# A change to a kernel

A Trainium2 kernel in Tile. Each change is traced through the code before it is run; then its result is given, and at the end why.

## The inputs

From the reference program:

~~~python
D_MODEL = 2048
BATCH = 1
SEQ = 512
DEPTH = 1
MEM_LEN = 256
ML_HEADS = 4
ML_QK = 256
ML_V = 512
ML_CHUNK = 64
CONV_W = 4
ML_QK_W = ML_HEADS * ML_QK
ML_V_W = ML_HEADS * ML_V
FOX_HEADS = 16
FOX_HD = 128
FOX_W = FOX_HEADS * FOX_HD
Q_BLOCK = 128
X_HEADS = 4
X_HD = D_MODEL // X_HEADS
PEER_HEADS = 8
N_KEYS = 128
N_EXPERTS = N_KEYS * N_KEYS
PEER_DK = 256
PEER_TOPK = 16
PEER_TOK_BLOCK = 128
LN_EPS = 1e-5
DN_ALPHA = (2 * DEPTH) ** 0.25
DN_BETA = (8 * DEPTH) ** -0.25
SPLIT_SIZES = (ML_QK_W, ML_QK_W, ML_V_W, ML_V_W, ML_HEADS, ML_HEADS,
               FOX_W, FOX_W, FOX_W, FOX_HEADS, D_MODEL, D_MODEL)
IN_PROJ_W = sum(SPLIT_SIZES)
kernel_name = 'hybrid_mlstm_fox_peer_deepnorm'
F32 = jnp.float32
_drawn_inputs = setup_inputs
def setup_inputs(seed: int = 0) -> dict:
    key = jax.random.key(seed)
    ks = jax.random.split(key, 24)
    nrm = lambda k, shape, s: jax.random.normal(k, shape, F32) * s
    dinv = D_MODEL ** -0.5
    gate_b = jnp.stack([nrm(ks[5], (DEPTH, ML_HEADS), 0.1),
                        jnp.linspace(3.0, 6.0, ML_HEADS)[None, :] + nrm(ks[6], (DEPTH, ML_HEADS), 0.1)], axis=1)
    return {
        'x': jax.random.normal(ks[0], (BATCH, SEQ, D_MODEL), F32),
        'mem': jax.random.normal(ks[1], (BATCH, MEM_LEN, D_MODEL), F32),
        'w_in': nrm(ks[2], (DEPTH, D_MODEL, IN_PROJ_W), dinv),
        'ml_conv_w': nrm(ks[3], (DEPTH, CONV_W, 2 * ML_QK_W), CONV_W ** -0.5),
        'ml_conv_b': nrm(ks[4], (DEPTH, 2 * ML_QK_W), 0.02),
        'ml_gate_b': gate_b,
        'ml_norm_w': 1.0 + nrm(ks[7], (DEPTH, ML_V_W), 0.02),
        'fox_f_b': jnp.linspace(1.0, 4.0, FOX_HEADS)[None, :] + nrm(ks[8], (DEPTH, FOX_HEADS), 0.1),
        'w_branch_ml': nrm(ks[9], (DEPTH, ML_V_W, D_MODEL), ML_V_W ** -0.5 * DN_BETA),
        'w_branch_fox': nrm(ks[10], (DEPTH, FOX_W, D_MODEL), FOX_W ** -0.5 * DN_BETA),
        'w_out': nrm(ks[11], (DEPTH, D_MODEL, D_MODEL), dinv * DN_BETA),
        'w_xq': nrm(ks[12], (DEPTH, D_MODEL, D_MODEL), dinv),
        'w_xkv': nrm(ks[13], (DEPTH, D_MODEL, 2 * D_MODEL), dinv),
        'w_xo': nrm(ks[14], (DEPTH, D_MODEL, D_MODEL), dinv * DN_BETA),
        'peer_wq': nrm(ks[15], (DEPTH, D_MODEL, PEER_HEADS * PEER_DK), dinv),
        'peer_sub_keys': nrm(ks[16], (DEPTH, PEER_HEADS, 2, N_KEYS, PEER_DK // 2), (PEER_DK // 2) ** -0.5),
        'peer_u': nrm(ks[17], (DEPTH, N_EXPERTS, D_MODEL), dinv),
        'peer_v': nrm(ks[18], (DEPTH, N_EXPERTS, D_MODEL), DN_BETA * PEER_HEADS ** -0.5),
        'ln_w': 1.0 + nrm(ks[19], (DEPTH, 3, D_MODEL), 0.02),
        'ln_b': nrm(ks[20], (DEPTH, 3, D_MODEL), 0.02),
    }
def setup_inputs(seed=0):
    import zlib
    import numpy as np
    out = dict(_drawn_inputs(seed))
    spreads = {}
    factors = {'ml_conv_b': 8.0, 'ml_norm_w': 8.0}
    for name, (base, spread) in spreads.items():
        noise = np.random.default_rng([zlib.crc32(name.encode()), seed]).standard_normal(out[name].shape)
        drawn = base * np.exp(spread * noise) if base else spread * noise
        out[name] = __import__('jax').numpy.asarray(drawn.astype(out[name].dtype))
    for name, factor in factors.items():
        out[name] = (out[name] * factor).astype(out[name].dtype)
    return out
~~~

## The kernel

This version passes the check below. Parts that the changes do not touch are left out, as marked.

~~~python
import math
from contextlib import ExitStack
import numpy as np
import concourse.bass as bass
import concourse.tile as tile
from concourse import mybir
from concourse.masks import make_identity
F32 = mybir.dt.float32
F32R = mybir.dt.float32r
BF16 = mybir.dt.bfloat16
I32 = mybir.dt.int32
U32 = mybir.dt.uint32
# ... lines 13 to 17 left out
P = 128
# ... lines 19 to 36 left out
J = 16
# ... lines 38 to 41 left out
def build(tc, I, out):
    nc = tc.nc
    NC_ = PKEYS
    with ExitStack() as ctx:
        cp = ctx.enter_context(tc.tile_pool(name="const", bufs=1))
        dp = ctx.enter_context(tc.tile_pool(name="scratch", bufs=1, space=DRAM))
        ps = ctx.enter_context(tc.tile_pool(name="ps", bufs=1, space=PSUM))
        wp = ctx.enter_context(tc.tile_pool(name="w", bufs=1))
        cnt, turn = [0], [0]
        def nm(s):
            cnt[0] += 1
            return f"{s}_{cnt[0]}"
        def pool(name, side=None):
            return tc.tile_pool(name=name, bufs=1, reuse_waits="tile", side=side)
        def shift(name, n, side=None):
            p = ExitStack()
            p.enter_context(pool(name, side)).tile([P, n // 4], F32, tag="shift", name=nm("shift"))
            return p
        ctx.enter_context(shift("base", 224, "right"))
        def mm_bank():
            return ps.tile([P, 512], F32, tag="mm", bufs=5, name=nm("mm"))
        def sm_bank():
            turn[0] = (turn[0] + 1) % 3
            if turn[0] == 2:
                return ps.tile([P, 512], F32, tag="s1", bufs=1, name=nm("sm"))
            return ps.tile([P, 512], F32, tag="s2", bufs=2, name=nm("sm"))
        def pair(pool, tag, bufs, n=512):
            h = pool.tile([P, n], F32R, tag=tag, bufs=bufs, name=nm(tag + "h"))
            l = pool.tile([P, n], F32R, tag=tag, bufs=bufs, name=nm(tag + "l"))
            return h, l
        def parts(a, b, n):
            return [(a[:, i:i + n], b[:, i:i + n]) for i in range(0, 512, n)]
        def drain(g):
            for _ in g:
                pass
        def mix(a, b, n):
            live = True
            for i, _ in enumerate(a):
                if live and int((i + 1) / n) > int(i / n):
                    live = next(b, 0) is None
        def after(i, j):
            tc.add_manual_dep(i.ins, j.ins.name, mybir.DependencyInfo(
                mybir.DependencyClass.NoSync, mybir.DependencyReason.DATA), reason="order")
        def pace(i, j):
            tc.add_manual_dep(i.ins, j.ins.name, mybir.DependencyInfo(
                mybir.DependencyClass.Sync, mybir.DependencyReason.DATA), reason="pace")
        ident = cp.tile([P, P], F32, tag="ident", name="ident")
        make_identity(nc, ident)
        warm = mm_bank()
        for i in range(40):
            nc.tensor.transpose(warm[:, :P], ident, ident)
        identb = cp.tile([P, P], BF16, tag="identb", name="identb")
        nc.vector.tensor_copy(identb, ident)
        caus = cp.tile([P, P], F32, tag="caus", name="caus")
        nc.gpsimd.memset(caus, 1.0)
        nc.gpsimd.affine_select(out=caus, in_=caus, pattern=[[1, P]], compare_op=ALU.is_ge,
                                fill=0.0, base=0, channel_multiplier=-1)
        maskb = cp.tile([P, P], BF16, tag="maskb", name="maskb")
        nc.gpsimd.memset(maskb, 0.0)
        nc.gpsimd.affine_select(out=maskb, in_=maskb, pattern=[[-1, P]], compare_op=ALU.is_ge,
                                fill=NEG, base=0, channel_multiplier=1)
        ones = cp.tile([P, 1], F32, tag="ones", name="ones")
        nc.vector.memset(ones, 1.0)
        tail = cp.tile([P, 16, 3], F32, tag="tail", name="tail")
        iota = cp.tile([P, P], F32, tag="iota", name="iota")
        ei = [cp.tile([P, P], I32, tag=f"ei{t}", name=f"ei{t}") for t in range(2)]
        nc.gpsimd.iota(ei[0], pattern=[[1, P]], base=0, channel_multiplier=0)
        nc.vector.tensor_copy(iota, ei[0])
        def const_in(name, shape):
            t = cp.tile(shape, F32, tag=name, name="c_" + name)
            nc.gpsimd.dma_start(t, I[name])
            return t
        gbias = const_in("gate_b", [68, 1])
        convw = const_in("conv_w", [P, 16, 4])
        convb = const_in("conv_b", [P, 16])
        normw = const_in("norm_w", [P, 16])
        lnwT = const_in("ln_wT", [P, 3, 16])
        lnbT = const_in("ln_bT", [P, 3, 16])
        cols = cp.tile([P, 2, TB, 4], F32, tag="cols", name="cols")
        gg = [cp.tile([P, P], F32, tag=f"gg{t}", name=f"gg{t}") for t in range(2)]
        ticks = []
        raws = {"n": 0, "pools": [wp], "idle": 0}
        def split(hi, lo, src):
            nc.scalar.copy(hi, src)
            return nc.vector.tensor_sub(lo, src, hi.bitcast(F32))
        def load_raw(src, n=2048):
            raws["n"] += 1
            raws["idle"] = raws["idle"] + 1 if jobs and state["done"] >= len(jobs) else 0
            if raws["idle"] > 6 and raws["n"] % 2:
                raw = rows_tile("raw")
# ... lines 132 to 138 stand in the diff
                raws["order"] = (raws["order"][0] - 1, i) if raws["order"][0] > 1 else None
            return raw
        put = []
        ring = {"n": 0, "tiles": [wp.tile([P, 4096], F32R, tag="ring", name="ring0")]}
        def add_ring(p):
            ring["tiles"].append(p.tile([P, 4096], F32R, tag="ring", name=nm("ring")))
        def shares(raw, cost, hold=None):
            wide = len(ring["tiles"]) > 1
            for i in range(1 if wide else 2):
                ring["n"] += 1
                if wide:
                    t = ring["tiles"][ring["n"] % len(ring["tiles"])]
                    hi, lo, src = t[:, 0:2048], t[:, 2048:4096], raw
                else:
                    t, o = ring["tiles"][0], (ring["n"] % 2) * 1024
                    hi, lo = t[:, o:o + 1024], t[:, 2048 + o:3072 + o]
                    src = raw[:, i * 1024:(i + 1) * 1024]
                for c in range(0, 2048 if wide else 1024, 1024):
                    x = nc.scalar.copy(hi[:, c:c + 1024], src[:, c:c + 1024])
                    if hold is not None:
                        after(x, hold)
# ... lines 160 to 165 stand in the diff
                    f(s, cost * (2 if wide else 1))
                yield (hi, lo, 0, 2048) if wide else (hi, lo, i * 1024, 1024)
        def aps(src):
            return src if isinstance(src, list) else [src[i] for i in range(src.shape[0])]
        def group_ws(src, X, nb, evac):
            src = aps(src)
            n = nb * P
            per = 2 if nb == 2 else 1
            banks = [mm_bank() for _ in range(4 // per)]
            last = 4 * len(src) - 1
            first = {}
            def mm(s, w, x, start=False, stop=False):
                o = banks[s // per][:, (s % per) * n:(s % per + 1) * n]
                i = nc.tensor.matmul(o, w, x, start=start and s % per == 0, stop=stop and s % per == per - 1)
                if s not in first:
                    first[s] = i
                    if s % per:
                        after(i, first[s - 1])
            for kt, ap in enumerate(src):
                raw = load_raw(ap)
                for wh, wl, o, w in shares(raw, nb):
                    for kk in range(w // 512):
                        k = 4 * kt + o // 512 + kk
                        xh, xl = X[k]
                        for s in range(4):
                            c = slice(kk * 512 + s * P, kk * 512 + (s + 1) * P)
                            mm(s, wh[:, c], xh, start=k == 0)
                            mm(s, wh[:, c], xl)
                    for kk in range(w // 512):
                        k = 4 * kt + o // 512 + kk
                        xh, xl = X[k]
                        for s in range(4):
                            c = slice(kk * 512 + s * P, kk * 512 + (s + 1) * P)
                            mm(s, wl[:, c], xh, stop=k == last)
                if kt < len(src) - 1:
                    yield
            for b in range(4 // per):
                evac(b, banks[b][:, :per * n])
            yield
        def group_as(src, X, nb, evac):
            src = aps(src)
            banks = [mm_bank() for _ in range(nb)]
            last = 4 * len(src) - 1
            for kt, ap in enumerate(src):
                raw = load_raw(ap)
                for wh, wl, o, w in shares(raw, nb):
                    for kk in range(w // 512):
                        k = 4 * kt + o // 512 + kk
                        xh, xl = X[k]
                        c = slice(kk * 512, (kk + 1) * 512)
                        for t in range(nb):
                            tt = slice(t * P, (t + 1) * P)
                            nc.tensor.matmul(banks[t], xh[:, tt], wh[:, c], start=k == 0, stop=False)
                            nc.tensor.matmul(banks[t], xl[:, tt], wh[:, c], start=False, stop=False)
                    for kk in range(w // 512):
                        k = 4 * kt + o // 512 + kk
                        xh, xl = X[k]
                        c = slice(kk * 512, (kk + 1) * 512)
                        for t in range(nb):
                            tt = slice(t * P, (t + 1) * P)
                            nc.tensor.matmul(banks[t], xh[:, tt], wl[:, c], start=False, stop=k == last)
                if kt < len(src) - 1:
                    yield
            for t in range(nb):
                evac(t, banks[t])
            yield
        def turn4(src):
            bank = sm_bank()
            for s in range(4):
                nc.tensor.transpose(bank[:, s * P:(s + 1) * P], src[:, s * P:(s + 1) * P], ident)
# ... lines 236 to 259 left out
        wi = I["w_in"]
        r0s = ExitStack()
        r0 = r0s.enter_context(pool("r0"))
# ... lines 263 to 265 left out
        def gates_stage(gp):
            gw = gp.tile([P, 16, 68], F32, tag="graw", name="gw")
            nc.sync.dma_start(gw, I["gate_w"])
            gwh = gp.tile([P, 16, 68], F32R, tag="gwh", name="gwh")
            gwl = gp.tile([P, 16, 68], F32R, tag="gwl", name="gwl")
            split(gwh, gwl, gw)
# ... lines 272 to 276 left out
            raw = load_raw(I["x0T"])
            for q in range(4):
                a, b = pr0()
                split(a, b, raw[:, q * 512:(q + 1) * 512])
# ... lines 281 to 283 left out
            for i in range(4):
                raw = load_raw(I["x1T"][i], 1536)
                for q in range(4):
                    a, b = pair(gp, "gx", 4, 384)
                    split(a, b, raw[:, q * 384:(q + 1) * 384])
# ... lines 289 to 315 left out
            for tb in range(TB):
                for w, src in enumerate((gi, m)):
                    o = (w * TB + tb) * 4
                    nc.tensor.transpose(pt[:, o:o + 4], src[s4, tb * P:(tb + 1) * P], ident[s4, 32:36])
# ... lines 320 to 343 left out
        def ml0(mp, hT, m0):
            def mt(tag, bufs, n=512):
                return mp.tile([P, n], F32, tag=tag, bufs=bufs, name=nm(tag))
            for h in range(ML_H):
                box = {}
                def ev_qk(t, b, h=h, box=box):
# ... lines 350 to 352 left out
                    pre = mp.tile([P, 4, P + 4], F32, tag="pre", bufs=2, name=nm("pre"))
                    nc.vector.memset(pre[:, :, 0:4], 0.0)
                    nc.scalar.copy(pre[:, :, 4:], bank.rearrange("p (s c) -> p s c", s=4))
                    q = mt("qk", 2)
                    for i in range(2):
                        nc.vector.tensor_copy(tail[:, 8 * i + 2 * h:8 * i + 2 * h + 2], pre[:, 2 * i:2 * i + 2, P + 1:])
                        for s in range(2):
                            c = 2 * i + s
                            conv(q[:, c * P:(c + 1) * P], pre[:, c], 8 * i + 2 * h + s)
# ... lines 362 to 399 left out
            for g in range(4):
# ... lines 401 to 404 left out
                def ev_b(t, b, box=box):
                    nc.vector.tensor_mul(box["g"], box["g"], b)
                    m0.append(box["g"])
                yield from group_as(wi[12 + g], X0, 1, ev_g)
                yield from group_as(I["w_br_ml"][g], hT, 1, ev_b)
        def fx0(fp, yT, m0, G):
            def ft(tag, bufs, n=512):
                return fp.tile([P, n], F32, tag=tag, bufs=bufs, name=nm(tag))
            for qd in range(4):
# ... lines 414 to 437 left out
                for s in range(4):
                    sl = slice(s * P, (s + 1) * P)
                    i = nc.tensor.matmul(bank[:, sl], box["q"][:, sl], box["k"][:, sl], start=True, stop=False)
                    if j is not None:
                        after(i, j)
                    j = nc.tensor.matmul(bank[:, sl], identb, maskb, start=False, stop=True)
                    after(j, i)
# ... lines 445 to 461 left out
                split(a, l, bank)
                yT.extend(parts(a, l, P))
            sg = []
            def ev_g(t, b):
                sg.append(ft("sg", 4))
# ... lines 467 to 469 left out
            def ev_b(t, b):
# ... lines 471 to 475 left out
                split(a, l, bank)
                G.extend(parts(a, l, P))
            for g in range(4):
                yield from group_as(I["w_br_fx"][g], yT, 1, ev_b)
# ... lines 480 to 486 left out
        def ml1(mp, X, hpool, hT):
# ... lines 488 to 490 left out
            for h in range(ML_H):
                qk = {}
                def ev_qk(s, b, h=h, qk=qk):
                    j = 8 * (s // 2) + 2 * h + s % 2
                    t = mt("pre", 3, n + 4)
# ... lines 496 to 516 left out
                for sb in range(TB):
# ... lines 518 to 524 left out
                    pts.append((p, q0))
# ... lines 526 to 541 left out
                for c in range(4):
# ... lines 543 to 550 left out
                    hT.append((a, b))
            for g in range(4):
# ... lines 553 to 556 left out
                for i, _ in enumerate(group_ws(I["w_br_ml"][g], hT, 3, ev_b)):
                    yield
                    if i == 1:
                        for q in range(4):
                            sg.append(mt("qk", 6, n))
                            nc.sync.dma_start(sg[q], sgd[g * 4 + q])
        def fx1(X, ypool, yT, galloc, G):
            n = 384
            with pool("fxa", side="right") as fp:
# ... lines 566 to 573 left out
                def fox_head(h, q, k, kp, vs, off):
# ... lines 575 to 577 left out
                    for t in range(3):
# ... lines 579 to 584 left out
                        after(j, i)
# ... lines 586 to 594 left out
                        pr.append(p)
                    pts = []
                    for kb in range(TB):
# ... lines 598 to 607 left out
                        pts.append(w)
# ... lines 609 to 613 left out
                    split(a, l, bank[:, :n])
                    yT.append((a, l))
# ... lines 616 to 638 left out
            with pool("fxg", side="right") as gp:
# ... lines 640 to 648 left out
                for g in range(4):
                    def ev_b(s, b, g=g):
# ... lines 651 to 656 left out
                        split(a, l, t)
                        G.append((a, l))
                    yield from group_ws(I["w_br_fx"][g], yT, 3, ev_b)
        class Ends:
# ... lines 661 to 665 left out
            def residual(self, X_, W, first):
                nb, r = self.nb, self.r
                self.sts = self.xp.tile([P, 2, 32], F32, tag="sts", bufs=3, name=nm("rst"))
                for g in range(4):
                    def ev(t, b, g=g):
                        if first:
                            xr = self.t("f", 3)
                            rows = slice((self.b0 + t) * P, (self.b0 + t + 1) * P)
                            self.ld.dma_start(xr, I["x"][rows, g * 512:(g + 1) * 512])
                            r[t][g] = self.rp.tile([P, 512], F32, tag="r", bufs=4 * nb, name=nm("r"))
                        else:
                            xr = r[t][g]
                        nc.vector.scalar_tensor_tensor(r[t][g], xr, ALPHA, b, op0=ALU.mult, op1=ALU.add)
                        nc.vector.bn_stats(self.sts[:, t, 6 * g:6 * g + 6], r[t][g])
                    yield from group_as(W[g], X_, nb, ev)
            def norm(self, i, o, alloc, dst, mid=None):
# ... lines 682 to 686 left out
                last = nc.vector.scalar_tensor_tensor(v[3], v[0], -1.0, v[2], op0=ALU.mult, op1=ALU.mult)
                if mid:
                    mid(last)
                cpb = 4 // nb
                w = nb * P
                for g in range(4):
# ... lines 693 to 700 left out
                    for cc in range(nb):
# ... lines 702 to 715 left out
                                nc.vector.tensor_scalar(f[:, sl], bank[:, sl], lw_, lb_, op0=ALU.mult, op1=ALU.add)
                        a, l = alloc()
                        if a.shape[1] == 512:
                            split(a, l, f)
                            o.extend(parts(a, l, w))
                        else:
                            av = a.rearrange("p (s c) -> p s c", s=2)[:, :, 0:w]
                            split(av, l.rearrange("p (s c) -> p s c", s=2), f.rearrange("p (s c) -> p s c", s=2))
                            o.extend((av[:, i], l[:, i * w:(i + 1) * w]) for i in range(2))
                        fs.append(f)
                    for t in range(nb):
                        bank = sm_bank()
                        for c in range(4):
                            q = (c % cpb) * w + t * P
                            nc.tensor.transpose(bank[:, c * P:(c + 1) * P], fs[c // cpb][:, q:q + P], ident)
                        nc.scalar.copy(r[t][g], bank)
                        if dst:
                            self.st.dma_start(x2d[self.b0 + t, :, g], r[t][g])
            def attend(self, X1, alloc, PT):
                nb = self.nb
                for hp in range(2):
                    got = {}
                    def ev(t, bank, got=got):
                        p = self.t("p", 2)
                        st = self.xp.tile([P, 6], F32, tag="xst", bufs=4, name=nm("xst"))
                        bv = bank.rearrange("p (h m) -> p h m", h=2)
                        nc.vector.tensor_reduce(out=st[:, 0:2], in_=bv, axis=AX.X, op=ALU.max, negate=True)
                        for h in range(2):
                            sl = slice(h * MEM, (h + 1) * MEM)
                            nc.scalar.activation(p[:, sl], bank[:, sl], AF.Exp, bias=st[:, h:h + 1],
                                                 accum_out=st[:, 2 + h:3 + h])
                        nc.vector.reciprocal(st[:, 4:6], st[:, 2:4])
                        for h in range(2):
                            sl = slice(h * MEM, (h + 1) * MEM)
                            if self.b0:
                                nc.scalar.activation(p[:, sl], p[:, sl], AF.Copy, scale=st[:, 4 + h:5 + h])
                            else:
                                nc.vector.tensor_scalar(p[:, sl], p[:, sl], st[:, 4 + h:5 + h], None, op0=ALU.mult)
                        got[t] = p
                    yield from group_as([Ad[hp, i].rearrange("p a b c -> p (a b c)") for i in range(4)], X1, nb, ev)
                    cpb, w = 4 // nb, nb * P
                    for b in range(nb):
                        bank = sm_bank()
                        for c in range(cpb):
                            s = cpb * b + c
                            for t in range(nb):
                                nc.tensor.transpose(bank[:, c * w + t * P:c * w + (t + 1) * P],
                                                    got[t][:, s * P:(s + 1) * P], ident)
                        a, l = alloc()
                        split(a, l, bank)
                        PT.extend(parts(a, l, w))
        Bv = [[Bd[g, i].rearrange("p a c -> p (a c)") for i in range(2)] for g in range(4)]
        def mem_stage(xp, MT):
            for h in range(X_H):
                KT = []
                def ev_k(b, bank, KT=KT):
                    a, l = pair(xp, "kv", 8)
                    nc.scalar.activation(a, bank, AF.Copy, scale=X_D ** -0.5)
                    nc.vector.scalar_tensor_tensor(l, bank, X_D ** -0.5, a.bitcast(F32),
                                                   op0=ALU.mult, op1=ALU.subtract)
                    KT.extend(parts(a, l, MEM))
                yield from group_ws(I["w_xkv"][h], MT, 2, ev_k)
                for g in range(4):
                    def ev_a(b, bank, g=g, h=h):
                        t = xp.tile([P, 512], F32, tag="mo", bufs=3, name=nm("mo"))
                        nc.scalar.copy(t, bank)
                        nc.gpsimd.dma_start(Ad[h // 2, g, :, 2 * b:2 * b + 2, h % 2],
                                            t.rearrange("p (s c) -> p s c", s=2))
                    yield from group_ws([I["w_xqT"][g, h]], KT, 2, ev_a)
            for h in range(X_H):
# ... lines 786 to 792 stand in the diff
                    def ev_b(m, bank, g=g, h=h):
                        t = xp.tile([P, 512], F32, tag="mo", bufs=3, name=nm("mo"))
                        nc.scalar.copy(t, bank)
                        j = 2 * h + m
                        nc.gpsimd.dma_start(Bd[g, j // 4, :, j % 4], t)
                    yield from group_as([I["w_xo"][g, h]], VT, 2, ev_b)
        class Choice:
            def __init__(self, pl, tp, nb, lean=False):
                self.tp, self.nb, self.lean, self.gate = tp, nb, lean, None
                self.sel = {n: [pl.tile([P, P], F32, tag=f"{n}{t}", name=nm(f"sel_{n}{t}")) for t in range(nb)]
                            for n in ("i0", "i1")}
                self.gates = pl.tile([P, nb, P], F32, tag="g2", name=nm("sel_g"))
                self.sel["g"] = [self.gates[:, t] for t in range(nb)]
            def top16(self, vals, n, v, ix):
                i = nc.vector.max(out=v[:, 0:8], in_=vals)
                if self.gate is not None:
                    after(i, self.gate)
                nc.vector.max_index(out=ix[:, 0:8], in_max=v[:, 0:8], in_values=vals)
                m = self.tp.tile([P, P], F32, tag="rep", bufs=2, name=nm("rep"))
                nc.vector.match_replace(out=m[:, :n], in_to_replace=v[:, 0:8], in_values=vals, imm_value=-3.4e38)
                nc.vector.max(out=v[:, 8:16], in_=m[:, :n])
                nc.vector.max_index(out=ix[:, 8:16], in_max=v[:, 8:16], in_values=m[:, :n])
            def select(self, t, h0, sc):
                sel = self.sel
                def w(tag, shape, dt=F32, bufs=2):
                    return self.tp.tile([P] + list(shape), dt, tag=tag, bufs=bufs, name=nm(tag))
                v, ix = w("v", [4, 16]), w("ix", [4, 16], U32)
                for j in range(4):
                    self.top16(sc[:, j * P:(j + 1) * P], P, v[:, j], ix[:, j])
                ixf = w("ixf", [4, 16])
                nc.vector.tensor_copy(ixf, ix)
                cand = w("cand", [2, 112], bufs=1)
                vv = v.rearrange("p (h q) k -> p h q k", q=2)
                ii = ixf.rearrange("p (h q) k -> p h q k", q=2)
                full = [P, 2, 16, 16]
                for o, i0, n, m in ((0, 0, 4, 16), (64, 4, 12, 4)):
                    nc.vector.tensor_tensor(cand[:, :, o:o + n * m].rearrange("p h (a b) -> p h a b", a=n),
                                            vv[:, :, 0, i0:i0 + n].unsqueeze(3).to_broadcast([P, 2, n, m]),
                                            vv[:, :, 1, 0:m].unsqueeze(2).to_broadcast([P, 2, n, m]), op=ALU.add)
                b, pos = w("b", [2, 16]), w("pos", [3, 2, 16], U32)
                for j in range(2):
                    self.top16(cand[:, j], 112, b[:, j], pos[:, 0, j])
                for q, n in ((1, 4), (2, 2)):
                    nc.vector.tensor_scalar(pos[:, q], pos[:, 0], n, None, op0=ALU.logical_shift_right)
                pp = w("pp", [3, 2, 16])
                nc.vector.tensor_copy(pp, pos)
                pf = w("pf", [2, 2, 16])
                nc.vector.scalar_tensor_tensor(pf[:, 0], pp[:, 2], 12.0, pp[:, 1], op0=ALU.subtract, op1=ALU.max)
                nc.vector.tensor_scalar(pp[:, 2], pf[:, 0], 4.0, 48.0, op0=ALU.mult, op1=ALU.add)
                nc.vector.scalar_tensor_tensor(pp[:, 2], pf[:, 0], 16.0, pp[:, 2], op0=ALU.mult, op1=ALU.min)
                nc.vector.tensor_sub(pf[:, 1], pp[:, 0], pp[:, 2])
                it = iota[:, 0:16].unsqueeze(1).unsqueeze(1).to_broadcast(full)
                sl = slice(h0 * 16, h0 * 16 + 32)
                for q, n in ((0, "i0"), (1, "i1")):
                    eq = w("eq", [2, 16, 16], bufs=1)
                    nc.vector.tensor_tensor(eq, pf[:, q].unsqueeze(3).to_broadcast(full), it, op=ALU.is_equal)
                    nc.vector.tensor_mul(eq, eq, ii[:, :, q].unsqueeze(2).to_broadcast(full))
                    nc.vector.tensor_reduce(out=sel[n][t][:, sl].rearrange("p (h k) -> p h k", h=2), in_=eq,
                                            axis=AX.X, op=ALU.add)
                nc.vector.tensor_tensor(sel["g"][t][:, sl].rearrange("p (h k) -> p h k", h=2), b,
                                        b[:, :, 0:1].to_broadcast([P, 2, 16]), op=ALU.subtract)
            def soften(self):
                nb = self.nb
                e = self.gates.rearrange("p t (h k) -> p (t h) k", k=16)
                sm = self.tp.tile([P, 8 * nb], F32, tag="s", bufs=2, name=nm("s"))
                nc.scalar.activation(e, e, AF.Exp)
                nc.vector.tensor_reduce(out=sm, in_=e, axis=AX.X, op=ALU.add)
                nc.vector.reciprocal(sm, sm)
                nc.vector.tensor_tensor(e, e, sm.unsqueeze(2).to_broadcast([P, 8 * nb, 16]), op=ALU.mult)
            def run(self, X2, ld):
                tp, nb = self.tp, self.nb
                for g in range(4):
                    qT = {}
                    ks = tp.tile([P, 4, P], F32, tag="keysT", bufs=2 - self.lean, name=nm("keysT"))
                    if nb == 1:
                        ld.dma_start(ks, I["keysT"][:, 4 * g:4 * g + 4])
# ... lines 869 to 876 left out
                    if nb == 1:
                        yield from group_as(I["peer_wq"][g], X2, 1, ev_q)
                    else:
                        for i, _ in enumerate(group_ws(I["peer_wq"][g], X2, 2, ev_q)):
                            yield
                            if i == 2:
                                after(ld.dma_start(ks, I["keysT"][:, 4 * g:4 * g + 4]), raws["last"])
# ... lines 884 to 908 left out
        def gather(table, t, k, s):
            rows = rows_tile("rows")
            i = nc.gpsimd.indirect_dma_start(out=rows, out_offset=None, in_=I[table],
# ... lines 912 to 918 left out
        def job_u(t, k, s):
# ... lines 920 to 922 left out
            def use(s2):
# ... lines 924 to 929 left out
                after(i, s2)
# ... lines 931 to 934 left out
        def job_v(t, k, s):
            rows = gather("peer_v", t, k, s)
            def use(s2):
# ... lines 938 to 943 left out
                after(i, s2)
# ... lines 945 to 955 left out
        def fin_load():
            del lw[:]
            for n in ("ln_w", "ln_b"):
                t = rows_tile("lw")
                nc.sync.dma_start(t, I[n][2].partition_broadcast(P))
                lw.append(t)
        def fin_gathered(t):
            acc = tok[t]["x2l"]
            st = gat["pool"].tile([P, 32], F32, tag="fst", bufs=2, name=nm("fst"))
            for g in range(4):
                nc.vector.bn_stats(st[:, 6 * g:6 * g + 6], acc[:, g * 512:(g + 1) * 512])
            nc.vector.bn_aggr(st[:, 24:26], st[:, 0:24])
            for q in range(2):
                sl = slice(q * 1024, (q + 1) * 1024)
                i = fin_low(acc[:, sl], st, lw[0][:, sl])
            fin_head(st)
            for q in range(2):
                sl = slice(q * 1024, (q + 1) * 1024)
                fin_high(acc[:, sl], st, lw[1][:, sl])
                nc.sync.dma_start(out[t * P:(t + 1) * P, sl], acc[:, sl])
            return i
        def add_jobs(t):
            jobs.extend((f, t, k) for f in (job_u, job_v) for k in range(NC_))
        def tick(s, cost):
            n = state["n"] = state["n"] + 1
            state["s"] = s
            while state["later"] and state["later"][0][0] <= n:
                state["later"].pop(0)[1](s)
            state["credit"] = min(state["credit"] + state["rate"] * cost * state["mult"], 2.0)
            while state["credit"] >= 1.0 and state["done"] < len(jobs):
                state["credit"] -= 1.0
                f, t, k = jobs[state["done"]]
                state["done"] += 1
                state["later"].append((n + state["lag"], f(t, k, s)))
        def set_rate(units):
            state["rate"] = (len(jobs) - state["done"]) / units
            state["credit"] = 0.0
        ms_ = ExitStack()
        ms_.enter_context(shift("memt0", 64, "right"))
        mtp = ms_.enter_context(pool("memt", side="right"))
        wx = ExitStack()
        wx.enter_context(shift("wx0", 192, "right"))
        raws["pools"].append(wx.enter_context(pool("wx", side="right")))
        add_ring(raws["pools"][1])
        hT, yT, m0, G0 = [], [], [], []
        def take(g, n):
            for _ in range(n):
                next(g, 0)
        def behind(g, n, free=1):
            def mid(last):
                take(g, free)
                ring["gate"] = last
                take(g, n - free)
                ring["gate"] = None
            return mid
        def first_block():
            with pool("ml0") as mp:
                yield from ml0(mp, hT, m0)
            with pool("fx0") as fp:
                yield from fx0(fp, yT, m0, G0)
            e["wr"] = ExitStack()
            add_ring(e["wr"].enter_context(pool("wr0")))
            e["xs"] = ExitStack()
            e["x"] = Ends(e["xs"].enter_context(pool("xa0")), 0, 1, nc.gpsimd, nc.gpsimd)
            yield from e["x"].residual(G0, I["w_out"], True)
        e = {}
        def late_parts(src, n, alloc, w):
            class Lazy:
                def __init__(self):
                    self.l = []
                def __getitem__(self, k):
                    while len(self.l) <= k:
                        raw = load_raw(src[len(self.l) * n // (4 * w)], w * 4)
                        for q in range(4):
                            a, b = alloc()
                            split(a, b, raw[:, q * w:(q + 1) * w])
                            self.l += [(a[:, i:i + n], b[:, i:i + n]) for i in range(0, w, n)]
                    return self.l[k]
            return Lazy()
        MT = late_parts(I["memT"], MEM, lambda: pair(mtp, "M", 16), 512)
        MT[0]
        with shift("mem0", 64, "right"), pool("mem", side="right") as xp:
            ms = mem_stage(xp, MT)
            for _ in range(3):
                next(ms)
            with pool("gates", side="right") as gp:
                gates_stage(gp)
            take(ms, 4)
            mix(first_block(), ms, MIX)
            X1, X2, PT = [], [], []
            e["x"].norm(0, X1, pr0, False, behind(ms, 2))
            take(ms, 2)
            mix(e["x"].attend(X1, pr0, PT), ms, 1)
            drain(ms)
        wx.close()
        del raws["pools"][1:], ring["tiles"][1]
        ms_.close()
        big = ExitStack()
        ap_ = big.enter_context(pool("bigA", side="right"))
        def prA():
            return pair(ap_, "A", 32, 384)
        X = late_parts(I["x1T"], 384, prA, 384)
        bs = ExitStack()
        hp_ = []
        def prB():
            return pair(hp_[0], "B", 32, 384)
        hT, yT, G = [], [], []
        mls = ExitStack()
        def second():
            with pool("mlg", side="right") as gp:
                g = ml1_gates(gp, X)
                yield next(g)
                raws["pools"] = [wp, gp]
                yield from g
# ... lines 1070 to 1076 stand in the diff
        take(ml, 1)
        with pool("pick0") as pp:
            c = Choice(pp, pp, 1, True)
            mix(c.run(X2, nc.gpsimd), ml, 2)
            c.indices(0)
        del ring["tiles"][1:]
        e["wr"].close()
        r0s.close()
        gat["pool"] = ctx.enter_context(pool("gat"))
        hp_.append(bs.enter_context(pool("bigB")))
        add_jobs(0)
        set_rate(820.0)
        ticks.append(tick)
        drain(ml)
        mls.close()
# ... lines 1092 to 1098 stand in the diff
            return pair(bp, "B", 16)
        xs = ExitStack()
        xp = xs.enter_context(pool("xa1"))
        rs = ExitStack()
        e1 = Ends(xp, 1, 1, nc.sync, nc.scalar, rs.enter_context(pool("xr1")))
        e2 = Ends(xp, 2, 2, nc.sync, nc.scalar)
        Gb = [(h[:, :P], l[:, :P]) for h, l in G]
# ... lines 1106 to 1112 stand in the diff
        drain(res)
        big.close()
        cs = ExitStack()
        cpl = cs.enter_context(pool("x1c", side="right"))
        res = e1.residual(PTb, Bv, False)
        e2.norm(0, X1c, lambda: pair(cpl, "X", 16), False, behind(res, 3, 2))
        att = e2.attend(X1c, pr1, PTc)
        mix(res, att, 2)
        e1.norm(1, X2b, pr1, True, behind(att, 2))
        rs.close()
        with pool("pick1") as pp:
            c = Choice(pp, pp, 1)
            cr = c.run(X2b, nc.sync)
            for i in range(15):
                next(cr)
                if i % 5 == 4:
                    take(att, 1)
            drain(att)
            cs.close()
            ctx.enter_context(shift("x2c0", 64, "right"))
            fpl = ctx.enter_context(pool("x2c", side="right"))
            ctx.enter_context(shift("x2p0", 224, "right"))
            xlead = ctx.enter_context(pool("x2p", side="right")).tile([P, 528], F32R, tag="X0", name="X0h")
            def prX(n=[0]):
                n[0] += 1
                if n[0] > 1:
                    return pair(fpl, "X", 15)
                return xlead, fpl.tile([P, 512], F32R, tag="X", bufs=15, name=nm("Xl"))
            res = e2.residual(PTc, Bv, False)
            take(res, 1)
            next(cr)
            drain(res)
            next(cr)
            def mid(last):
                c.gate = last
                take(cr, 1)
                ring["gate"] = last
                take(cr, 2)
                ring["gate"] = None
            e2.norm(1, X2, prX, True, mid)
            next(cr, 0)
            c.indices(1)
        pre = ExitStack()
        pp = pre.enter_context(pool("pre", side="right"))
        while state["done"] < len(jobs):
            raise RuntimeError(f"{len(jobs) - state['done']} jobs left")
        add_jobs(1)
        state["lag"] = 2
        set_rate(980.0)
        state["mult"] = 0.65
        xs.close()
        bb.close()
        gap = ctx.enter_context(pool("gap"))
        rws = ExitStack()
        rw = rws.enter_context(pool("rw"))
        gas, at = {}, [0]
        ahead = [min(NC_, max(LOOK, c + 2 * GA - 2)) for c in range(NC_)]
        turn_ = list(range(J, LOOK)) + list(range(J)) + list(range(LOOK, NC_))
        spilled = {turn_[a] // 2 for a in range(LOOK - 2 * GA + 2)}
        abank = [None]
        def next_a(hold=None):
            c = turn_[at[0]]
            at[0] += 1
            if c % 2 == 0:
                abank[0] = ps.tile([P, 512], F32, tag="s2", bufs=2, name=nm("pa"))
            bank = abank[0][:, (c % 2) * H:(c % 2 + 1) * H]
            raw = load_raw(I["uT"][c])
            for uh, ul, o, w in shares(raw, 2.1, hold):
                for kk in range(w // P):
                    k = o // P + kk
# ... lines 1183 to 1185 left out
                    if k == 0 and c % 2:
                        after(i, abank[1])
# ... lines 1188 to 1195 left out
            if c % 2:
                def evac(x, pa=abank[0]):
                    ga = gap.tile([P, 512], F32, tag="ga", bufs=GA, name=nm("ga"))
                    i = nc.scalar.activation(ga, pa, AF.Gelu)
                    if x is not None:
                        after(i, x)
# ... lines 1202 to 1205 left out
                if state["put"]:
                    put.append(evac)
                else:
                    evac(None)
        raws["pools"], raws["one"], raws["n"] = [wp, rw, wp, gap, rw], gap, -1
        raws["order"] = (6, None)
# ... lines 1212 to 1221 left out
        raws["pools"] = [wp, gap, wp]
# ... lines 1223 to 1226 left out
        gp = gs.enter_context(pool("gbuild", side="right"))
# ... lines 1228 to 1262 left out
        pre.close()
        mn = ctx.enter_context(pool("main"))
# ... lines 1265 to 1267 left out
        def late(i):
            after(i, state["s"])
# ... lines 1270 to 1281 left out
        def stage_h(c):
# ... lines 1283 to 1286 left out
            ga = gas.pop(c // 2)
            gv = ga.rearrange("p (c b t) -> p c b t", c=2, t=64)
            i = nc.vector.tensor_mul(gv, gv, gt.rearrange("p b c t -> p c b t"))
            after(i, state["s"])
            a, b = pair(mn, "hp", J + 2)
            split(a, b, ga)
            hs[c], hs[c + 1] = parts(a, b, H)
        fst, nxt_h = {}, [2]
        def stage_o(c0, dh, fill):
            banks = [[o_bank() for g in range(2)] for t in range(HB)]
            last = c0 + J == NC_
            for jj in range(J // 2):
                if last and dh and jj == J // 2 - 5:
                    if state["done"] < len(jobs):
                        raise RuntimeError(f"{len(jobs) - state['done']} jobs left")
                    while state["later"]:
                        state["later"].pop(0)[1](state["s"])
                    fin_load()
                raw = load_raw(I["vD"][c0 // 2 + jj, dh])
                for vh, vl, o, w in shares(raw, 2.0):
# ... lines 1307 to 1315 left out
                    end = last and dh and jj == J // 2 - 1
# ... lines 1317 to 1331 left out
                if last and dh and jj == J // 2 - 4:
                    first_norm = fin_gathered(1)
            for t in range(HB):
                for g in range(2):
# ... lines 1336 to 1338 left out
                    else:
                        i = nc.vector.tensor_add(o, o, banks[t][g])
                        if last and dh:
                            after(i, first_norm)
                if last:
# ... lines 1344 to 1369 left out
        while put:
            put.pop(0)(None)
# ... lines 1372 to 1392 left out
def layout(a):
# ... lines 1394 to 1401 left out
    pieces.append(w[:, GML:GML + D])
    for q in range(4):
        pieces += [w[:, c + 512 * q:c + 512 * q + 512] for c in (FQ, FK, FV)]
    pieces.append(w[:, GFX:GFX + D])
# ... lines 1406 to 1421 left out
    for n, k in (("w_br_ml", "w_branch_ml"), ("w_br_fx", "w_branch_fox"), ("w_out", "w_out"),
                 ("w_xkv", "w_xkv"), ("w_xo", "w_xo"), ("peer_wq", "peer_wq")):
# ... lines 1424 to 1432 left out
    r["memT"] = _rows(a["mem"][0])
    return r
def kernel(**inputs):
# ... lines 1436 to 1438 left out
    arrays, I = {}, {}
    for name, a in layout({n: np.asarray(v) for n, v in inputs.items()}).items():
        arrays["in_" + name] = a = np.ascontiguousarray(a)
        I[name] = nc.dram_tensor("in_" + name, a.shape, mybir.dt.from_np(a.dtype), kind="ExternalInput").ap()
    out = nc.dram_tensor("out", (S, D), F32, kind="ExternalOutput").ap()
    with tile.TileContext(nc, schedule_with_timeline_sim=True) as tc:
        build(tc, I, out)
    r = run_bass_kernel_spmd(nc, [arrays], core_ids=[0])
    return r.results[0]["out"].reshape(1, S, D)
~~~

## The check

Each version is built for the chip and then run in the instruction-level simulator with its race detector on. The run must end, and the outputs must be finite and agree with the reference within bounds. A version can fail by a data race, a semaphore race, a deadlock, NaN or inf, wrong values, a read of memory that it has not written, or a refusal by the build. The simulator fills memory that was never written with NaN and refuses most reads of bytes that still belong to an earlier tile. Tile gives a tile its slot at its first write; tiles of one tag take their slots in the order in which the code first writes them, while other ready work may be reordered; a deadlock over slots is found when the kernel is built.

## Change 1, to the kernel above

~~~diff
--- before.py
+++ after.py
@@ -132,7 +132,17 @@
             else:
                 p = raws["pools"][raws["n"] % len(raws["pools"])]
                 raw = p.tile([P, 2048], F32, tag="raw", bufs=1 if p is raws.get("one") else 2, name=nm("raw"))
-            i = raws["last"] = nc.sync.dma_start(raw[:, :n], src)
+            if raws["n"] <= 2:
+                if raws["n"] == 2:
+                    nc.sync.dma_start(raw[:, :1024], src[:, :1024])
+                    raws.pop("rest")()
+                    i = nc.sync.dma_start(raw[:, 1024:], src[:, 1024:])
+                else:
+                    i = nc.sync.dma_start(raw[:, :1024], src[:, :1024])
+                    raws["rest"] = lambda: nc.sync.dma_start(raw[:, 1024:], src[:, 1024:])
+            else:
+                i = nc.sync.dma_start(raw[:, :n], src)
+            raws["last"] = i
             if raws.get("order"):
                 if raws["order"][1] is not None:
                     after(i, raws["order"][1])
@@ -160,6 +170,8 @@
                 while put:
                     put.pop(0)(x)
                 s = nc.vector.tensor_sub(lo, src, hi.bitcast(F32))
+                if "once" in ring:
+                    after(s, ring.pop("once"))
                 if ring.get("gate") is not None:
                     after(s, ring["gate"])
                 for f in ticks:
@@ -786,7 +798,7 @@
                 VT = []
                 def ev_v(b, bank, VT=VT):
                     a, l = pair(xp, "kv", 8)
-                    split(a, l, bank)
+                    ring["once"] = split(a, l, bank)
                     VT.extend(parts(a, l, MEM))
                 yield from group_ws(I["w_xkv"][4 + h], MT, 2, ev_v)
                 for g in range(4):
@@ -1070,7 +1082,7 @@
                 raws["pools"] = [wp]
             yield from ml1(mls.enter_context(pool("ml1", side="right")), X, prB, hT)
         ml = second()
-        take(ml, 2)
+        take(ml, 3)
         mix(e["x"].residual(PT, Bv, False), ml, 2)
         e["x"].norm(1, X2, pr0, True, behind(ml, 1))
         e["xs"].close()
@@ -1092,7 +1104,7 @@
         drain(fx1(X, prB, yT, prA, G))
         bs.close()
         ctx.enter_context(shift("w20", 192))
-        add_ring(ctx.enter_context(pool("w2")))
+        w2 = ctx.enter_context(pool("w2"))
         bb = ExitStack()
         bp = bb.enter_context(pool("bB"))
         def pr1():
@@ -1106,7 +1118,12 @@
         Gc = [(h[:, P:], l[:, P:]) for h, l in G]
         X1b, X1c, X2b, X2, PTb, PTc = [], [], [], [], [], []
         res = e2.residual(Gc, I["w_out"], True)
-        mix(e1.residual(Gb, I["w_out"], True), res, 2)
+        rb = e1.residual(Gb, I["w_out"], True)
+        take(rb, 1)
+        add_ring(w2)
+        take(rb, 1)
+        take(res, 1)
+        mix(rb, res, 2)
         e1.norm(0, X1b, pr1, False, behind(res, 2))
         take(res, 2)
         mix(e1.attend(X1b, pr1, PTb), res, 2)
~~~

### Trace

1. The diff, in order.
   - `load_raw`: calls with `raws["n"] <= 2` split the DMA into columns 0-1023 and 1024-2047 of a `raw` tile. Call 2 runs the closure stored under `raws["rest"]`.
   - `shares`: a one-shot order edge from its `tensor_sub`, held in `ring["once"]`.
   - `ev_v`: stores the result of `split` in `ring["once"]`.
   - `second()`: `take(ml, 2)` becomes `take(ml, 3)`.
   - Pool `w2` is opened at the same place, but `add_ring` on it moves later.
   - The first residuals of `e1` and `e2` are advanced by hand: one `rb` step, `add_ring(w2)`, one `rb`, one `res`, then `mix(rb, res, 2)`.

2. First calls of `load_raw`. `raws` starts as `{"n": 0, ...}`, and the call does `raws["n"] += 1`. Among the printed lines the first caller in execution is `MT[0]`, since `gates_stage`, the groups and the late parts are only definitions before it. Lines 236 to 259 and 263 to 265 are left out, so an earlier call there cannot be excluded, though nothing printed points to one. With `MT[0]` as call 1, the pools are `[wp, wx]`, so 1 % 2 = 1 chooses `wx`. The `raw` tile has 2048 fp32 columns, 8192 bytes per partition.

3. Who writes the tile of call 1? The branch with `n == 1` issues `i = nc.sync.dma_start(raw[:, :1024], src[:, :1024])` and stores a lambda for the rest. The lambda is not called there. `raw` and `src` in it are locals of that call, so the closure would later address the right tile. Bytes 0-4095 are written and bytes 4096-8191 are not.

4. Who reads it, and when? `MT` is `late_parts(I["memT"], MEM, ..., 512)`, so w = 512 and n = 256. `MT[0]` enters `while len(self.l) <= k` with length 0 and calls `load_raw(src[0], 2048)`. The inner loop is `for q in range(4)`, without a yield.
   - q=0: `split(a, b, raw[:, 0:512])`, written.
   - q=1: columns 512-1023, written.
   - q=2: columns 1024-1535, no writer yet.
   - q=3: columns 1536-2047, no writer yet.
   Both `nc.scalar.copy(hi, src)` and `nc.vector.tensor_sub(lo, src, ...)` read them.

5. Could the second call supply the bytes before those reads run? Call 2 comes from the first `next(ms)`: `group_ws(I["w_xkv"][0], MT, 2, ev_k)` does `raw = load_raw(ap)`, and there `raws.pop("rest")()` issues the missing DMA. In program order it stands after the four splits. Tile derives dependencies from the order of accesses, so the late DMA is a write after a read and is made to wait for the splits. No schedule puts it in front of them. Call 1 therefore reads 4096 bytes per partition that have no writer.

6. Are those bytes perhaps written earlier by something else? `wx` is opened just before, on the right side, after `shift` tiles that nobody writes. This is the first `raw` tile in it. The slot holds nothing from this kernel; no printed line stores there. The read is of never-written memory, which the simulator fills with NaN.

7. Does call 2 itself hold together? Its tile is in `wp` (2 % 2 = 0). It gets both halves, with the pop between them, before `shares` reads it. The key exists because call 1 set it. The two DMAs write disjoint halves of one tile. This call is sound.

8. Later trips: `raws["n"]` is reset by `raws["pools"], raws["one"], raws["n"] = [wp, rw, wp, gap, rw], gap, -1`. The next call has n = 0, which satisfies `raws["n"] <= 2` and is not 2. It takes the else branch: first half only, closure stored. n = 1 does the same in `rw` and overwrites `raws["rest"]`. n = 2 pops only the closure of n = 1. The second half of the n = 0 tile is never loaded. Where this call comes from `next_a`, `shares(raw, 2.1, hold)` reads all 2048 columns at once. The caller after the reset is among lines 1212 to 1221, left out, but `load_raw` misfills whichever tile comes first. This fault does not depend on step 2's hidden lines, and it too leaves bytes unwritten under the new tile.

9. `ring["once"]`: is anything assigned that has no `.ins`? `split` returns `nc.vector.tensor_sub(...)`, an instruction. `ev_v` runs for b = 0 and 1, and the second overwrites the first. The next `shares` does `after(s, ring.pop("once"))`, an edge from a later Vector instruction to an earlier one. It is the same direction as `ring["gate"]`, NoSync, and creates no cycle from the printed lines.

10. `take(ml, 3)`: the first yield is from `ml1_gates`; lines 1070 to 1076 only partly show what follows, and the body of `ml1_gates` is left out. One more step of `ml` precedes the residual. If it is a group with nb = 3 it holds four `mm` banks, and a residual with nb = 1 holds one, which fits the five. The exact pool state at that step cannot be formed here; nothing printed shows a fault.

11. The `e1`/`e2` interleave. `e1.residual` holds one `mm` bank and `e2.residual` two: 3 of 5. `add_ring(w2)` happens while `rb` is suspended between `kt` steps. The earlier `shares` loop is exhausted by then, so `wide` is evaluated freshly at the next step. The narrow ring uses `ring["tiles"][0]` in halves and the wide ring uses whole tiles; overlaps are tracked by Tile. With 16 steps each, `rb` has 14 left, which gives `res` 7, plus one taken by hand: 8, the same as before. This place closes.

12. Ranking. Step 4 is met first, at the very first load: half of a `raw` tile is split into `MT` pairs before its DMA exists. Step 8 repeats the kind of fault later, after the counter reset. Neither depends on timing. The NaN would travel on if nothing stopped the read, but the root and first event is the read of unwritten bytes. The forecast is a failure by a read of memory that was never written.

Verdict before the run: it reads memory that it has not written, or goes out of bounds (chance of passing: 3 in 100).

### Result

The version read memory that it had not written, or went out of bounds.

~~~text
RuntimeError: Attempt to read data for sbuf tensor raw_6_182 (id: 26) accessed memory that's uninitialized
~~~

## Trying a fix

Step 4 found this fault. `raw_6_182` is likely the first `raw` tile, the one that `MT[0]` splits: `nm` gives 6 after `shift`, `mm`, `shift`, `shift`, `ring`. Both halves must be issued ahead of the splits that read them; here both are loaded within the call. Step 8's repeat after the reset to -1 is mended too.

~~~diff
--- before.py
+++ after.py
@@ -133,12 +133,7 @@
                 p = raws["pools"][raws["n"] % len(raws["pools"])]
                 raw = p.tile([P, 2048], F32, tag="raw", bufs=1 if p is raws.get("one") else 2, name=nm("raw"))
-            if raws["n"] <= 2:
-                if raws["n"] == 2:
-                    nc.sync.dma_start(raw[:, :1024], src[:, :1024])
-                    raws.pop("rest")()
-                    i = nc.sync.dma_start(raw[:, 1024:], src[:, 1024:])
-                else:
-                    i = nc.sync.dma_start(raw[:, :1024], src[:, :1024])
-                    raws["rest"] = lambda: nc.sync.dma_start(raw[:, 1024:], src[:, 1024:])
+            if raws["n"] <= 2 and "one" not in raws:
+                nc.sync.dma_start(raw[:, :1024], src[:, :1024])
+                i = nc.sync.dma_start(raw[:, 1024:], src[:, 1024:])
             else:
                 i = nc.sync.dma_start(raw[:, :n], src)
~~~

Each of the first two loads now writes columns 0-1023 and 1024-2047 before any split reads them. The reset stores `raws["one"]`, so later calls with n of 0 to 2 take the whole-tile DMA. No tile, bank or tick is added. The remaining risk is a second fault hidden by the early stop, in `ring["once"]`, `take(ml, 3)` or the moved `add_ring(w2)`; the printed lines show none, so a pass is likely. Chance of passing: 88 in 100.

The patched version passed the check.

The run confirms that the first two loads, with both halves issued inside the call, give every split written bytes; the patched version was not run on a chip. The patch cures the fault. It gives up the interleaving of the two loads' halves: both halves of the first tile are now issued before either half of the second. The `"one" not in raws` guard was not tested alone. By the code the cure does not need it: both halves are issued inside the call with or without it. What it does is keep the calls after the reset on the whole-tile DMA, so that the `raws["order"]` edges, which are put on `i` alone, cover the whole load.

## Why change 1 failed

The deciding rule stands in the check: a read needs an earlier write. Tile orders accesses as the code makes them, so a DMA issued after the splits waits for them and cannot feed them. Before the change, one `nc.sync.dma_start(raw[:, :n], src)` was issued for all that the caller would read, before `load_raw` returned and so ahead of the splits in program order.

A chip would be harmed (not run): by the code, the splits would put whatever bytes SBUF held into half of the first `MT` parts, which feed the memory keys and values.

The trace in hindsight. The forecast was right. Step 4 decided it, with step 5 showing that the missing DMA comes too late. Step 2 left open whether hidden lines made an earlier `load_raw` call; the tile's name in the message, with the printed `nm` calls counted, points to the load of `MT[0]`. Step 8's second fault was not reached by the failing run; the patched version closes it because no branch defers a half any more. Step 10 rested on left-out lines of `ml1_gates`; `take(ml, 3)` stays in the patched version, as do the `ring["once"]` edge and the `w2` interleave of steps 9 and 11, and that version passed with them.

To carry over. When a load is split and its second half is deferred to a later call, check that every read of the deferred half comes after its DMA in program order; reads of the half already loaded may come before. Where the deferral is keyed on a call counter, also look for resets of that counter.
